# A change to a kernel

A Trainium2 kernel in raw Bass. Each change is traced through the code before it is run; then its result is given, and at the end why.

## The inputs

From the reference program:

~~~python
D_MODEL = 1024
BATCH = 1
SEQ = 256
DEPTH = 2
N_MEM = 256
XA_HEADS = 4
XA_HD = D_MODEL // XA_HEADS
W_A = D_MODEL
H_A = 8
HD_A = W_A // H_A
CONV_A = 4
C_RG = 8.0
W_B = D_MODEL // 2
POOL_WINDOWS = (2, 4, 8, 16)
G_B = len(POOL_WINDOWS)
HD_B = W_B // G_B
IN_AB = 2 * W_A + W_B
OUT_AB = W_A + W_B
CONV_C = 31
D_FF = 3 * D_MODEL
CONV_F = 3
EPS = 1e-6
N_EVEN = (DEPTH + 1) // 2
N_ODD = DEPTH // 2
DEPTH_2 = 1
HEAD_DIM = 64
BLOCK = 128
DIL_PATTERNS = ((128, 1), (512, 4), (2048, 16))
N_DIL_GROUPS = 3
DIL_HEADS_PER_GROUP = 8
DIL_HEADS = N_DIL_GROUPS * DIL_HEADS_PER_GROUP
DIL_WIDTH = DIL_HEADS * HEAD_DIM
DIL_MERGED = DIL_HEADS_PER_GROUP * HEAD_DIM
SWA_WINDOW = 128
SWA_Q_HEADS = 16
SWA_KV_HEADS = 2
SWA_Q_WIDTH = SWA_Q_HEADS * HEAD_DIM
SWA_KV_WIDTH = SWA_KV_HEADS * HEAD_DIM
IN_WIDTHS = (DIL_WIDTH, DIL_WIDTH, DIL_WIDTH, SWA_Q_WIDTH, SWA_KV_WIDTH, SWA_KV_WIDTH, D_MODEL, D_MODEL)
IN_WIDTH = sum(IN_WIDTHS)
MOE_GROUPS = 4
EXPERTS_PER_GROUP = 8
def setup_inputs(seed=0):
    out = dict(first_inputs(seed))
    for name, value in second_inputs(seed + 1).items():
        if name != "x":
            out[name + "_2"] = value
    return out
def setup_inputs(seed=0):
    import zlib
    import numpy as np
    out = dict(_drawn_inputs(seed))
    spreads = {}
    factors = {'a_gate_x_b': 8.0,
     'a_gate_a_b': 8.0,
     'c_norm': 8.501,
     'c_b_pw1': 14.597,
     'c_ln_b': 7.907,
     'c_b_pw2': 2.7,
     'xa_norm': 8.0,
     'xa_mem_norm': 6.512,
     'f_dw_b': 8.106,
     'b_group_2': 8.0,
     'b_router_2': 2.939,
     'c_dw_b': 8.0,
     'c_ln_g': 3.129}
    for name, (base, spread) in spreads.items():
        noise = np.random.default_rng([zlib.crc32(name.encode()), seed]).standard_normal(out[name].shape)
        drawn = base * np.exp(spread * noise) if base else spread * noise
        out[name] = __import__('jax').numpy.asarray(drawn.astype(out[name].dtype))
    for name, factor in factors.items():
        out[name] = (out[name] * factor).astype(out[name].dtype)
    return out
~~~

## The kernel

This version passes the check below. Parts that the changes do not touch are left out, as marked.

~~~python
from contextlib import ExitStack, contextmanager
import numpy as np
import concourse.bass as bass
from concourse import mybir
F32 = mybir.dt.float32
F32R = mybir.dt.float32r
ACT = mybir.ActivationFunctionType
ALU = mybir.AluOpType
AX = mybir.AxisListType
P = 128
T = 256
TT = T // P
D = 1024
KC = D // P
SLAB = 1024
EPS = 1e-6
NEG = -1e30
FF = 3 * D
FJ = FF // P
NE = 32
DE = 512
CAP = 64
PAIRS_E = NE // 2
EXPERT = 12
# ... lines 25 to 27 left out
EARLY_C = 5
XH = 4
POOLS = (2, 4, 8, 16)
# ... lines 31 to 37 stand in the diff
LEAD = 3
SLOPES_DIL = [2.0 ** (-8.0 * (h + 1) / 24) for h in range(24)]
SLOPES_SWA = [2.0 ** (-8.0 * (h + 1) / 16) for h in range(16)]
PHASES = [("abin", 20), ("gk", 12), ("v0", 8), ("about", 12), ("q0", 8), ("wo0", 8),
          ("f0", 3 * FJ), ("pw1", 16), ("k1", 8), ("cw", CW), ("v1", 8), ("pw2", 8), ("q1", 8), ("wo1", 8),
          ("f1", 3 * FJ), ("win", 62), ("brd", 4), ("brs", 8), ("wout", 8), ("moe", EXPERT * NE)]
S0, _n = {}, 0
for _name, _k in PHASES:
    S0[_name] = _n
# ... lines 47 to 81 left out
def before(m):
    return 3 * min(m, 4) + max(m - 4, 0)
# ... lines 84 to 127 left out
SHORT0, SHORT1 = -(-S0["win"] // RAW) * RAW, S0["moe"] // RAW * RAW
# ... lines 129 to 153 left out
class At:
    def __init__(self, base, step=0, i=None):
        self.base, self.step, self.i = base, step, i
    def __add__(self, k):
        return At(self.base + k, self.step, self.i)
    def of(self, f):
        a = f(self.base)
        if self.i is None:
            return a
        return self.i * (f(self.base + self.step) - a) + a
class Program:
    def __init__(self, eng, chain):
        self.eng, self.chain, self.count, self.last, self.before = eng, chain, {}, None, []
    def done(self, ins, sem=None):
        sem = self.chain if sem is None else sem
        if self.last is not None:
            self.before = self.before[-1:] + [(self.last, self.count[self.last.name])]
        ins.then_inc(sem, 1)
        base, k = self.count.get(sem.name, (None, 0))
        self.count[sem.name] = (base, k + 1)
        self.last = sem
    def fence(self, back=0):
        if self.last is not None:
            sem, (base, k) = self.before[-back] if back else (self.last, self.count[self.last.name])
            self.eng.wait_ge(sem, k if base is None else base + k)
    @contextmanager
    def loop(self, trips, raised, last):
        self.fence()
        before = {s.name: self.count.get(s.name, (None, 0))[1] for s in raised}
# ... lines 183 to 192 left out
def program(nc, stream, experts, cols_in, konst_in, masks_in, x_in, mem_in, router_in, out):
    ctx = ExitStack()
    with ctx:
        first_free = (nc.sbuf_base + 63) // 64 * 64
        def sb(name, where, at_kb, shape, dt=F32):
            return nc.alloc_sbuf_tensor_at(name, shape, dt, offset=first_free + OFF[where] + int(at_kb * KB))
        sems = {}
        def S(name):
            if name not in sems:
                sems[name] = ctx.enter_context(nc.semaphore(name))
            return sems[name]
        raw = sb("raw", "raw", 0, [P, RAW, SLAB])
        wh = sb("wh", "wh", 0, [P, SPLIT, SLAB], F32R)
        wl = sb("wl", "wl", 0, [P, SPLIT, SLAB], F32R)
        x = sb("x_res", "x", 0, [P, KC, T])
        ah = sb("ah", "ah", 0, [P, KC, T], F32R)
        al = sb("al", "al", 0, [P, KC, T], F32R)
        ax = sb("x_gained", "ah", 0, [P, KC, T])
        mh = sb("mh", "mh", 0, [P, KC, T], F32R)
        ml = sb("ml", "ml", 0, [P, KC, T], F32R)
        yh = sb("yh", "yh", 0, [P, 12, T], F32R)
        yl = sb("yl", "yl", 0, [P, 12, T], F32R)
        mem = sb("mem_t", "arena", 16, [P, KC, T])
        mem1 = sb("mem_t1", "arena", 34, [P, KC, T])
# ... lines 217 to 220 left out
        q_t = sb("q_t", "arena", 0, [P, KC, T])
        sq = sb("sq", "arena", 0, [P, KC, T])
        k_t = sb("k_t", "arena", 8, [P, KC, T])
        v_m = sb("v_m", "arena", 16, [P, TT, D])
        z = sb("z", "arena", 24, [P, 20, T])
        xr = sb("xr", "arena", 0, [P, KC, T])
        a_t = sb("a_t", "al", 0, [P, KC, T])
        pt = sb("pt", "arena", 24, [P, 2, TT, T])
        prob = sb("prob", "arena", 28, [P, 2, TT, T])
        hpad = sb("hpad", "arena", 24, [P, KC, T + CONV_C])
        shifted0 = sb("shifted0", "yh", 0, [P, EARLY_C, TURNS, T + CONV_C - TURNS + 1])
        shifted1 = sb("shifted1", "ah", 0, [P, KC - EARLY_C, TURNS, T + CONV_C - TURNS + 1])
        cv = sb("cv", "arena", 34, [P, KC, T])
        gpad = sb("gpad", "arena", 24, [P, 2, T + 2])
        cf = sb("cf", "arena", 27, [P, 2, T])
        uf = sb("uf", "arena", 29, [P, 2, T])
        hid = sb("hid", "arena", 31, [P, 2, T])
        q2 = sb("q2", "arena", 0, [P, 20, T])
        k2 = sb("k2", "arena", 20, [P, 13, T])
        v2 = sb("v2", "arena", 33, [P, TT, 1664])
# ... lines 241 to 273 stand in the diff
        slot_no = rk[:, KC * 36 + P:KC * 36 + P + CAP]
        place = sb("place", "konst", 2.5, [P, TT, NE])
        gates = sb("gates", "konst", 2.75, [P, TT, NE])
# ... lines 277 to 292 left out
        gain_squares = sb("gain_squares", "arena", 8, [P, KC, 32])
# ... lines 294 to 298 left out
        mem_rstd = sb("mem_rstd", "memr", 0, [P, T])
        pw = [ctx.enter_context(nc.psum_tensor(f"pw{n}", [P, 512], F32)) for n in range(4)]
# ... lines 301 to 309 left out
        raw_in = [S(f"raw_in{n}") for n in range(RAW)]
        moe_in = [S(f"moe_in{n}") for n in range(RING // 2)]
        early_in = [S(f"early_in{n}") for n in range(EXTRA // 2)]
# ... lines 313 to 316 left out
        sq_ready, stat_full, ms_ready = S("squares"), S("sums_full"), S("mean_square")
# ... lines 318 to 334 left out
        def wait_expert(eng, s):
            m = s + -S0["moe"]
            if m.base < EXTRA:
                eng.wait_ge(early_in[m.base // 2], 16)
            else:
                eng.wait_ge(moe_in[(m.base - EXTRA) % RING // 2], m.of(lambda n: 16 * ((n - EXTRA) // RING + 1)))
        def wait_slab(eng, s):
            eng.wait_ge(slab_done, s.of(lambda n: n + 1))
# ... lines 343 to 350 left out
        def wait_new_x(eng, phase, c):
            eng.wait_ge(acc_out, KC * ACCS[phase] + c + 1)
# ... lines 353 to 398 left out
        def _(sp):
            def load(s, d=None):
                b, d = s.base, d or s
                if b >= RAW:
                    was = s + -back_to_same(b)
                    if was.base < S0["moe"] and not unsplit(was.base):
                        wait_split(sp, was)
                    else:
                        wait_slab(sp, was)
                if b == SHORT1 + HALF:
                    sp.wait_ge(S("attn2_hi"), NH)
                src = stream[d.base] if d.i is None else \
                    stream[bass.ds(d.i * d.step + d.base, 1), :, :].rearrange("a p n -> (a p) n")
                sp.dma_start(raw[:, slot_of(b), :], src).then_inc(raw_in[slot_of(b)], 16)
            for half in range(2):
                sp.dma_start(x[:, 4 * half:4 * half + 4, :], x_in[:, 4 * half:4 * half + 4, :]).then_inc(x_landed[half], 16)
            for s in range(6 * RAW):
                load(At(s))
            def shift_out(lo, hi, dst, landed):
                n = T + CONV_C - TURNS + 1
                sp.wait_ge(S("glu_out"), hi)
                for turn in range(TURNS):
                    for b in range(P // 32):
                        sp.dma_start(dst[32 * turn:32 * turn + 32, :, b, :],
                                     hpad[32 * b:32 * b + 32, lo:hi, turn:turn + n]).then_inc(landed, 16)
            early, late = S0["cw"] // RAW - 6, -(-(S0["cw"] + CW) // RAW) + 1
            with sp.Fori(0, early) as i:
                for j in range(RAW):
                    load(At(6 * RAW + j, RAW, i))
            for s in range((early + 6) * RAW, late * RAW):
                load(At(s))
                if s == S0["k1"] + RAW - 4:
                    sp.wait_ge(S("conv_padding"), 1)
                    shift_out(0, EARLY_C, shifted0, S("shifted0_in"))
                if s == S0["k1"] + RAW + 1:
                    wait_slab(sp, At(S0["pw1"] + 15))
                    shift_out(EARLY_C, KC, shifted1, S("shifted1_in"))
            with sp.Fori(0, SHORT0 // RAW - late) as i:
                for j in range(RAW):
                    load(At(late * RAW + j, RAW, i))
# ... lines 439 to 451 stand in the diff
                return [EXPERT * p + k for k in range(8, EXPERT)]
            def load_experts(m, d):
# ... lines 454 to 476 stand in the diff
                    load_experts(At(n, 96, i), At(order[n // 2], 48, i))
            for n in range(376, 384, 2):
                load_experts(At(n), At(order[n // 2]))
            sp.wait_ge(S("overflow_known"), 1)
            over = sp.value_load(overflow[0:1, 0:1], min_val=0, max_val=1)
            with sp.If(over > 0):
                wait_slab(sp, At(NSLAB - 1))
                with sp.Fori(0, PAIRS_E) as i:
                    for e in range(2):
                        sp.wait_ge(S("dense_down"), i * 2 + (e + 1))
                        for j in range(EXPERT):
                            sp.dma_start(raw[:, j, :], experts[bass.ds(i * EXPERT + j, 1), :, e, :]
                                         .rearrange("a p n -> (a p) n")).then_inc(S("dense_in"), 16)
            for c in range(0, KC, 2):
                sp.wait_ge(S("x_final"), c + 2)
                sp.dma_start(out[:, c:c + 2, :], x[:, c:c + 2, :]).then_inc(S("out_done"), 16)
            sp.wait_ge(S("out_done"), 16 * KC // 2)
        @block.scalar
        def _(act):
            A = Program(act, S("scalar_chain"))
            def split(s):
                if s.base >= S0["moe"] or unsplit(s.base):
# ... lines 499 to 502 left out
                elif S0["q0"] <= s.base < S0["q0"] + SPLIT:
                    wait_slab(act, s + -(SPLIT + 12))
                elif s.base >= S0["gk"] + SPLIT:
                    wait_slab(act, s + -SPLIT)
                A.done(act.activation(wh[:, s.base % SPLIT, :], raw[:, slot_of(s.base), :], ACT.Copy), w_hi)
            def squares(src, ready, gain=None, name=None):
                if gain is not None:
                    for c in range(KC):
                        ready(c)
                        A.done(act.activation(ah[:, c, :], src[:, c, :], ACT.Copy, scale=gain_of(gain, c)), pair_hi)
                for c in range(KC):
                    ready(c)
                    A.done(act.activation(sq[:, c, :], src[:, c, :], ACT.Square), sq_ready)
            act.dma_start(cols[:], cols_in).then_inc(S("cols_in"), 16)
            act.dma_start(ident[:], konst_in[:, 0:P]).then_inc(S("const_in"), 16)
            act.wait_ge(S("constants"), 1)
            A.done(act.activation(sm[:, 127:128], mhalf[:, 0:1], ACT.Square))
            act.wait_ge(S("cols_in"), 16)
            for c in range(0, KC, 2):
# ... lines 522 to 526 left out
            squares(x, lambda c: None)
            act.wait_ge(S("mem_in"), 32)
            act.wait_ge(stat_full, 1)
            squares(mem, lambda c: None)
# ... lines 531 to 533 left out
            def mem_hi(l, c):
                act.wait_ge(S("mem_normed"), KC * l + c + 1)
                src = mem1 if l else mem
                A.done(act.activation(mh[:, c, :], src[:, c, :], ACT.Copy, scale=col(f"mem_norm{l}", c)), S("m_hi"))
# ... lines 538 to 656 left out
            squares(x, lambda c: wait_new_x(act, "about", c), "xa_norm0")
# ... lines 658 to 660 left out
            squares(x, lambda c: wait_new_x(act, "wo0", c), "f_norm0")
            glu("f0", FJ)
            squares(x, lambda c: wait_new_x(act, "f0", c), "c_norm")
# ... lines 664 to 692 left out
            squares(x, lambda c: wait_new_x(act, "pw2", c), "xa_norm1")
            cross(1)
            row_splits("wo1")
            squares(x, lambda c: wait_new_x(act, "wo1", c), "f_norm1")
            glu("f1", FJ)
            act.wait_ge(S("gain_squares"), 1)
            squares(x, lambda c: wait_new_x(act, "f1", c), "both")
            for n in range(46):
                split(At(S0["win"] + n + AHEAD))
            def turned_out2(m, g):
                act.wait_ge(S("a2_turned"), before(m) + g + 1)
                if before(m) + g >= 2:
                    act.wait_ge(S("a2_mixed"), before(m) + g - 1)
# ... lines 706 to 718 left out
            def mixed_out2(m):
                act.wait_ge(S("a2_mixed"), before(m + 1))
# ... lines 721 to 771 left out
            for c in range(KC):
                act.wait_ge(S("mixed"), c + 1)
                A.done(act.activation(yh[:, c, :], gt[:, c, :], ACT.Copy, scale=0.5), S("mixed_hi"))
                if c in (2, 4, 6):
                    split(At(S0["wout"] + c // 2 - 1 + AHEAD))
            for n in range(3, 5):
                split(At(S0["wout"] + n + AHEAD))
            squares(x, lambda c: wait_new_x(act, "wout", c))
            act.wait_ge(rstd_ready, NORMS["moe"] + 1)
            for j in range(4):
                act.wait_ge(S("h_turned"), j + 1)
                A.done(act.activation(htok_hi[:, j // 2, 512 * (j % 2):512 * (j % 2) + 512], pw[j][:, :], ACT.Copy,
                                      scale=rcol[:, j // 2:j // 2 + 1]), S("h_turned_hi"))
            def router_exps():
# ... lines 786 to 790 left out
                    act.wait_ge(S("expert_gap"), 1)
                    A.done(act.activation(rt[:, q, 2:3], rt[:, q, 3:4], ACT.Exp), S("expert_exp"))
            router_exps()
# ... lines 794 to 800 stand in the diff
                if h == 0:
                    wait_slab(act, At(gu_slab(p + 1) + 23, 96 if i is not None else 0, i) if p + 1 < PAIRS_E
                              else At(NSLAB - 1))
                A.done(act.activation(ye_hi[:, 512 * h:512 * h + 512], pw[2 + h][:, :], ACT.Copy), S("expert_out_hi"))
            def turned_out(p):
                act.wait_ge(S("hidden_turned"), (p + 1).of(lambda n: n))
                A.done(act.activation(ht[:], pw[2][:, :].rearrange("p (n s) -> p n s", n=4), ACT.Copy),
                       S("hidden_turned_out"))
            def back_out(p):
                act.wait_ge(S("slots_turned"), (p + 1).of(lambda n: n))
                A.done(act.activation(back[:, p.base % 2, :], pw[3][:, 0:T], ACT.Copy), S("slots_turned_out"))
            def period(p, i):
# ... lines 813 to 825 left out
                A.done(act.activation(silu[:], pw[0][:, :], ACT.Silu), S("silu"))
            for j in range(4):
                gather_out(At(j))
            moe_schedule(A, {S("expert_out_hi"): 8, S("hidden_turned_out"): 4, S("gathered_out"): 8,
                             S("slots_turned_out"): 4, S("silu"): 4}, S("silu"), period)
# ... lines 831 to 838 left out
            with act.If(over > 0):
                with act.Fori(0, NE) as i:
# ... lines 841 to 843 left out
                            .then_inc(S("dense_silu"), 1)
                    act.wait_ge(S("dense_turns"), i + 1)
                    for n in range(2):
                        act.activation(dense_turned[:, 2 * n:2 * n + 2, :],
                                       pw[n][:, :].rearrange("p (c t) -> p c t", c=2), ACT.Copy) \
                            .then_inc(S("dense_turned"), 1)
            squares(x, lambda c: wait_new_x(act, "moe", c))
        @block.gpsimd
        def _(pool):
            G = Program(pool, S("pool_chain"))
            def split(s):
                if s.base >= S0["moe"] or unsplit(s.base) or split_no(s.base) % 2 == 0:
                    return
                pool.wait_ge(w_hi, s.of(lambda n: split_no(n) + 1))
                G.done(pool.tensor_tensor(wl[:, s.base % SPLIT, :], raw[:, slot_of(s.base), :],
# ... lines 859 to 862 left out
            def rstd(name, dst=rcol, src=ms):
                pool.wait_ge(ms_ready, NORMS[name] + 1)
                G.fence()
                G.done(pool.tensor_tensor(dst, src, mhalf, ALU.pow), rstd_ready)
# ... lines 867 to 871 left out
            for n in range(20):
# ... lines 873 to 876 left out
                if n in (7, 10, 13, 16):
                    g = (n - 7) // 3
                    wait_emptied(pool, USE0["abin"] + g)
                    src = z[:, 16 + g, :]
                    for j in range(g + 1):
                        d, dst = 1 << j, t[2 + j % 2][:]
                        G.fence()
                        G.done(pool.tensor_copy(dst[:, 0:d], src[:, 0:d]))
                        G.done(pool.tensor_tensor(dst[:, d:T], src[:, d:T], src[:, 0:T - d], ALU.add))
                        src = dst
                    G.fence()
                    G.done(pool.tensor_tensor(src, src, inv[:, g, :], ALU.mult))
                    G.fence()
                    G.done(pool.tensor_tensor(z[:, 16 + g, :], src, z[:, 16 + g, :], ALU.subtract), S("pooled"))
# ... lines 891 to 953 left out
        def _(dve):
# ... lines 955 to 1055 left out
            def mem_lo(l, c):
                dve.wait_ge(S("m_hi"), KC * l + c + 1)
                src = mem1 if l else mem
# ... lines 1059 to 1339 left out
            for n in range(46):
# ... lines 1341 to 1360 left out
                for k in ([0, 1, 2] if n == 2 else [n] if n > 2 else []):
# ... lines 1362 to 1367 left out
                    elif k < 44:
                        if k % 4 == 3:
                            b = (k - 32) // 4
                            wait_slab(dve, At(S0["win"] + k))
# ... lines 1372 to 1377 left out
                    elif k == 45:
                        wait_slab(dve, At(S0["win"] + 45))
# ... lines 1380 to 1389 left out
            def gate_out(m, k):
                for phase, n in FILLS[m][k:k + 1]:
                    wait_slab(dve, At(S0["win"] + n))
# ... lines 1393 to 1396 left out
            def masked(m, g):
                kind = HEADS2[m][0]
                dve.wait_ge(S("a2_scores"), before(m) + g + 1)
                if 2 <= m < 6:
                    dve.wait_ge(S("a2_turned"), before(m - 1))
                elif m >= 8:
                    dve.wait_ge(S("a2_turned"), before(m - 3))
# ... lines 1404 to 1438 left out
            wait_split(dve, At(SHORT0 - 1))
# ... lines 1440 to 1539 left out
            def h_by_token_lo(j):
# ... lines 1541 to 1552 left out
            dve.wait_ge(rstd_ready, NORMS["moe"] + 1)
# ... lines 1554 to 1603 left out
            def y_lo(pp, h):
                dve.wait_ge(S("expert_out_hi"), pp.of(lambda n: 2 * n + h + 1))
# ... lines 1606 to 1608 left out
            def period(p, i):
# ... lines 1610 to 1620 left out
                dve.wait_ge(S("silu"), (pp + 1).of(lambda n: n))
                if p:
                    dve.wait_ge(S("hidden_turned"), pp.of(lambda n: n))
                dve.wait_ge(S("slot_gates"), (pp + 1).of(lambda n: 2 * n))
                V.done(dve.scalar_tensor_tensor(hide[:], silu[:], slot_gate[:, p % 2:p % 2 + 1], pw[1][:, :], ALU.mult, ALU.mult),
                       S("hidden_done"))
            moe_schedule(V, {S("expert_out_lo"): 8, S("hidden_done"): 4, S("slot_gates"): 8, S("onehot"): 4},
# ... lines 1628 to 1634 left out
            with dve.If(over > 0):
# ... lines 1636 to 1643 left out
                with dve.Fori(0, NE) as i:
# ... lines 1645 to 1651 left out
            take_sums("moe")
# ... lines 1653 to 1660 left out
        def _(pe):
            def tile3(dst, s, n, hi, lo, start, stop, **kw):
                w = slice(n * P, n * P + P)
                pe.matmul(dst, wh[:, s.base % SPLIT, w], hi, start=start, stop=False, **kw)
                pe.matmul(dst, wl[:, s.base % SPLIT, w], hi, start=False, stop=False, **kw)
                return pe.matmul(dst, wh[:, s.base % SPLIT, w], lo, start=False, stop=stop, **kw)
            def tile1(dst, s, n, src, start, stop, **kw):
                return pe.matmul(dst, raw[:, slot_of(s.base), n * P:n * P + P], src, start=start, stop=stop, **kw)
            def sq_sums(name, bank=0, weights=None):
                for c in range(KC):
                    pe.wait_ge(sq_ready, KC * sq_no(name) + max(c, 2 * bank + 1) + 1)
                    rows = slice(32 * (c % 4), 32 * (c % 4) + 32)
                    last = pe.matmul(acc[bank][rows, 0:T], ones[:, 0:32] if weights is None else weights[:, c, :],
                                     sq[:, c, :], start=(c < 4), stop=(c >= 4),
                                     skip_group_check=True)
                last.then_inc(stat_full, 1)
            def norm_column(name, bank=0):
                pe.wait_ge(parts_ready, NORMS[name] + 1)
                for q in range(TT):
                    last = pe.matmul(acc[bank][:, q:q + 1], parts_of(name)[:, q * P:q * P + P], ones[:, 0:1], start=True, stop=True)
                last.then_inc(col_full, 1)
            def norm_spread(name, bank=0):
                pe.wait_ge(diag_ready, TT * spread_no(name))
                for q in range(TT):
                    last = pe.matmul(acc[bank][:, T + q * P:T + q * P + P], ones[:], diag[:, q, :], start=True, stop=True)
# ... lines 1686 to 1699 left out
            def col_phase(name, n, hi, lo, ready=None, hook=None, straight=None, s_off=0, u_off=0):
# ... lines 1701 to 1703 left out
                for k in range(straight):
                    if u0 + k >= 4:
                        wait_emptied(pe, u0 + k - 4)
                    col_slab(At(s0 + k), u0 + k, hi, lo, None, ready if k == 0 else None)
                    if hook:
                        hook(k)
                if n > straight:
                    with pe.Fori(0, (n - straight) // 4) as i:
                        for j in range(straight, straight + 4):
                            col_slab(At(s0 + j, 4, i), u0 + j, hi, lo, i * 4 + (v0 + j - 3))
            def lead(phase, name, pair):
# ... lines 1715 to 1717 left out
                def lows(n):
                    for k in range(KC):
                        if n == 0:
                            pe.wait_ge(pair_lo, KC * PAIRS[pair] + k + 1)
                        last = pe.matmul(pw[(u0 + n) % 4][:, 0:T], w_at(wh, n, k), al[:, k, :], start=False,
# ... lines 1723 to 1766 left out
            def value_slab(s, kk, banks, hi, lo, between=None):
                wait_split(pe, s)
                slot = s.base % SPLIT
# ... lines 1770 to 1981 left out
            col_phase("k1", 8, mh, ml, lambda k: pe.wait_ge(S("m_lo"), KC + k + 1))
# ... lines 1983 to 1999 left out
            for q in range(TT):
                wait_emptied(pe, u + q - 4)
                dst, slot, tk = pw[(u + q) % 4][:, 0:P], s.base % SPLIT, slice(q * P, q * P + P)
# ... lines 2003 to 2020 left out
            def branch_slab(phase, n, inside=None):
                if n == 0 and phase == "brd":
                    pe.wait_ge(acc_out, KC * ACCS[phase])
                    pe.wait_ge(S("a2_masked"), 2 * before(5))
                pe.wait_ge(S("attn2_lo"), n + (5 if phase == "brs" else 1))
                def taken(c):
                    if phase == "brs" and n == 0 and c % 2 == 0:
                        pe.wait_ge(acc_out, KC * (ACCS["brs"] - 1) + c + 2)
# ... lines 2029 to 2032 left out
            def scores(m, g):
                kind = HEADS2[m][0]
                if m == 5:
                    pe.wait_ge(S("a2_pt"), 2 * before(4))
                elif 2 <= 3 * m + g and m < 4:
                    pe.wait_ge(S("a2_masked"), 2 * (3 * m + g - (2 if g == 2 else 1 if g == 0 else 3) + 1))
                elif m >= 4:
                    pe.wait_ge(S("a2_masked"), 2 * before(m))
# ... lines 2041 to 2046 left out
                last.then_inc(S("a2_scores"), 1)
            def turn2(m, g):
                pe.wait_ge(S("a2_prob"), 4 * m + 4)
                if m < 4:
                    if before(m) + g:
                        pe.wait_ge(S("a2_pt"), 2 * (before(m) + g))
# ... lines 2053 to 2060 left out
            def mix2(m, g):
                kind, G_ = HEADS2[m][0], groups(m)
                pe.wait_ge(S("a2_pt"), 2 * (before(m) + g + 1))
# ... lines 2064 to 2072 left out
            drain(USE0["win"] + 41)
            pe.wait_ge(acc_out, KC * ACCS["brd"])
            pe.wait_ge(rstd_b_ready, NORMS["final"] + 1)
            for m in range(NH + 1):
# ... lines 2077 to 2093 left out
                elif m == 4:
# ... lines 2095 to 2106 left out
                elif m == 5:
# ... lines 2108 to 2116 left out
            for n in range(KC):
                pe.wait_ge(S("mixed_lo"), n + 1)
                row_slab(At(S0["wout"] + n), n, n == 0, n == KC - 1, wout_of)
            pe.wait_ge(S("router_gained"), 1)
            def router(c):
                wait_new_x(pe, "wout", c)
                for q in range(TT):
                    last = pe.matmul(acc[1][:, 64 * q:64 * q + 36], x[:, c, q * P:q * P + P], rw[:, c, :],
                                     start=(c == 0 and q == 0), stop=(c == KC - 1), skip_group_check=True)
                return last
            for c in range(4):
                router(c)
            sq_sums("moe")
            router(4)
            router(5)
            norm_column("moe")
            router(6)
            router(7).then_inc(S("router_full"), 1)
            pe.wait_ge(S("h_ready"), KC)
            pe.wait_ge(S("attn2_lo"), NH)
            for j in range(4):
                for n in range(4):
                    last = pe.transpose(pw[j][:, n * P:n * P + P],
                                        hf[:, 4 * (j % 2) + n, (j // 2) * P:(j // 2) * P + P], ident[:])
                last.then_inc(S("h_turned"), 1)
# ... lines 2142 to 2150 left out
            def gather_part(j, part, first, last):
                for n in range(2):
                    c = 2 * (j % 4) + n
                    for q in range(TT):
                        ins = pe.matmul(gather_bank(j)[:, n * T:n * T + T], part[:, q, c * P:c * P + P],
                                        onehot[:, j // 4 % 2, q, :], start=(first and n == 0 and q == 0),
                                        stop=(last and q == 1), skip_group_check=True)
                return ins
            def gather(j):
                gather_part(j.base, htok_hi, True, False)
                gather_part(j.base, htok_lo, False, True).then_inc(S("gathered"), 1)
            def both(s, stationary, bank, first, last):
                wait_expert(pe, s)
                for h in range(2):
                    for e in range(2):
                        rows = slice(CAP * e, CAP * e + CAP)
                        ins = pe.matmul(pw[bank + h][rows, :], stationary(e),
                                        expert_pair(s.base - S0["moe"])[:, e, 512 * h:512 * h + 512], start=first, stop=last,
# ... lines 2169 to 2171 left out
            def turn(p):
                pe.wait_ge(S("hidden_done"), (p + 1).of(lambda n: n))
                for c in range(DE // P):
                    last = pe.transpose(pw[2][:, c * P:c * P + P], hide[:, c * P:c * P + P], ident[:])
                last.then_inc(S("hidden_turned"), 1)
            def turn_slots(p):
                w = slice(2 * CAP * (p.base % 2), 2 * CAP * (p.base % 2) + 2 * CAP)
                hot = [onehot[:, p.base // 2 % 2, q, w].bitcast(F32) for q in range(TT)]
# ... lines 2180 to 2186 left out
            def zero_sums(first):
                for c in range(KC):
                    last = pe.matmul(acc_of(c), zeros[:, 0:P], zeros[:], start=(first and c % 2 == 0),
                                     stop=not first, skip_group_check=True)
                return last
            def scatter(p, i):
                pp = per_trip(p, i)
                ending = p == PAIRS_E - 1
                if not ending:
                    pe.wait_ge(S("expert_out_lo"), pp.of(lambda n: 2 * n + 2))
                pe.wait_ge(S("slots_turned_out"), (pp + 1).of(lambda n: n))
                for c in range(KC):
                    if ending and c % 4 == 0:
                        pe.wait_ge(S("expert_out_lo"), 2 * p + 1 + c // 4)
                    for part in (ye_hi, ye_lo):
                        last = pe.matmul(acc_of(c), part[:, c * P:c * P + P], back[:, p % 2, :],
                                         start=False, stop=(p == PAIRS_E - 1 and part is ye_lo),
# ... lines 2204 to 2207 left out
            def down(p, s0, i):
                for k in range(DE // P):
                    both(At(s0 + 2 * k, 96 if i is not None else 0, i),
                         lambda e: ht[:, k, CAP * e:CAP * e + CAP], 2, k == 0, k == DE // P - 1)
            def period(p, i):
# ... lines 2213 to 2215 left out
                if p and p % 2 == 0:
                    pe.wait_ge(S("gathered_out"), pp.of(lambda n: 2 * n + 4))
                for k in range(KC):
# ... lines 2219 to 2225 stand in the diff
                        else:
                            pe.wait_ge(S("gathered_out"), 6)
# ... lines 2228 to 2232 left out
                    if k == 3 and p < 14:
                        if p % 2 == 0:
                            pe.wait_ge(S("onehot"), pp.of(lambda n: n + 4))
# ... lines 2236 to 2255 left out
            pe.wait_ge(S("zeros"), 1)
            pe.wait_ge(S("h_turned_hi"), 4)
            pe.wait_ge(S("onehot"), 2)
            for j in range(4):
                if j == 3:
                    pe.wait_ge(S("overflow_known"), 1)
                gather_part(j, htok_hi, True, False)
            for j in range(4):
                pe.wait_ge(S("h_turned_lo"), 2 if j < 2 else 4)
                gather_part(j, htok_lo, False, True).then_inc(S("gathered"), 1)
            period(0, None)
            period(1, None)
            with pe.Fori(0, 3) as i:
# ... lines 2269 to 2273 left out
            pe.wait_ge(S("expert_out_lo"), 2 * last_p)
# ... lines 2275 to 2280 left out
            with pe.If(over > 0):
# ... lines 2282 to 2284 left out
                with pe.Fori(0, NE) as i:
                    pe.wait_ge(S("dense_in"), i * (16 * EXPERT) + 16 * EXPERT)
                    for q in range(TT):
                        for h in range(2):
                            for k in range(KC):
                                last = pe.matmul(pw[2 * q + h][:, :], dense_h[:, k, q * P:q * P + P],
                                                 raw[:, k, 512 * h:512 * h + 512], start=(k == 0), stop=(k == KC - 1))
                    last.then_inc(S("dense_products"), 1)
                    pe.wait_ge(S("dense_hidden"), i * 2 + 2)
                    for c in range(DE // P):
# ... lines 2295 to 2299 left out
                    for k in range(DE // P):
                        for c in range(KC):
                            last = pe.matmul(acc_of(c), raw[:, 8 + k, c * P:c * P + P], dense_turned[:, k, :],
                                             start=False, stop=False, skip_group_check=True)
                    last.then_inc(S("dense_down"), 1)
                last = zero_sums(False)
                last.then_inc(S("dense_down"), 1)
            sq_sums("out")
            norm_column("out")
            norm_spread("out")
def heads_at(kind, h, g):
    if kind == "d":
        n = 8 * g + h
        return n // 2, n // 2, 64 * (n % 2)
# ... lines 2314 to 2316 left out
def _col_slabs(w):
    k, n = w.shape
    return w.reshape(k // P, P, n // P, P).transpose(2, 1, 0, 3).reshape(n // P, P, SLAB)
def _row_slabs(w):
    return w.reshape(-1, P, SLAB)
def _value_slabs(w):
    return w.reshape(4, 2, P, -1, 512).transpose(3, 0, 2, 1, 4).reshape(-1, P, SLAB)
def _glu_slabs(g, u, d, J):
    out = np.empty((3 * J, P, SLAB), np.float32)
# ... lines 2326 to 2330 left out
def _conv_slabs(w):
    out = np.zeros((CW, TURNS, 32, STEPS, P // 32, 32), np.float32)
# ... lines 2333 to 2337 left out
    return out.reshape(CW, P, SLAB)
# ... lines 2339 to 2341 left out
def _layout(i):
    a = {k: np.asarray(v) for k, v in i.items()}
    w_in = a["ab_w_in"][0]
    gates = np.zeros((4, P, SLAB), np.float32)
# ... lines 2346 to 2350 left out
    gates_keys = np.concatenate([gates[:, None], _col_slabs(a["xa_wk"][0]).reshape(4, 2, P, SLAB)], 1)
    gates_keys = gates_keys.reshape(12, P, SLAB)
    pw1 = _col_slabs(a["c_w_pw1"][0])
    pw1 = np.stack([pw1[:8], pw1[8:]], 1).reshape(16, P, SLAB)
# ... lines 2355 to 2358 left out
    win = [_col_slabs(qd), _col_slabs(kd), _col_slabs(qs), _value_slabs(vd), _col_slabs(ks), _col_slabs(vs),
# ... lines 2360 to 2366 left out
    experts = np.concatenate([both, a["w_e_down_2"][0].reshape(NE, DE // P, P, SLAB)], 1)
    experts = experts.reshape(PAIRS_E, 2, EXPERT, P, SLAB).transpose(0, 2, 3, 1, 4).reshape(-1, P, 2, SLAB)
# ... lines 2369 to 2426 left out
~~~

## The check

Each version is built for the chip and then run in the instruction-level simulator with its race detector on. The run must end, and the outputs must be finite and agree with the reference within bounds. A version can fail by a data race, a semaphore race, a deadlock, NaN or inf, wrong values, a read of memory that it has not written, or a refusal by the build. The simulator fills memory that was never written with NaN and refuses most reads of bytes that still belong to an earlier tile. The race detector takes semaphore waits and drains, with what follows from them, as order. Queue order serves between TensorE's matmuls and transposes, except in the row-tile case below; on another engine it does not order a compute instruction's write after an earlier compute instruction's read, whatever the distance. It also counts as data races, when nothing orders them, two engines on one PSUM bank and 32-partition quadrant, reads included; two matmuls from different row tiles of one tiling mode into one bank and quadrant; and two Pool instructions in which different Q7 cores both read or both write the same 16 partitions, the cores being counted from each operand's start partition. A wait on an engine's compute instruction covers its earlier compute instructions. Most reads of SBUF or PSUM bytes last written under another tensor's name are refused, padding included.

## Change 1, to the kernel above

~~~diff
--- before.py
+++ after.py
@@ -31,7 +31,7 @@
 RAW = 12
 HALF = RAW // 2
 RING = 32
-EXTRA = 4
+EXTRA = 8
 SPLIT = 4
 AHEAD = 3
 LEADS = ("xa0", "f0", "c", "xa1", "f1", "mix")
@@ -241,33 +241,38 @@
         gt = sb("gt", "mh", 0, [P, 16, T])
         sc = sb("sc", "raw", 24, [P, 2, 2, 3, 3 * P])
         pt2 = sb("pt2", "raw", 42, [P, 4, 3 * P])
-        hf = sb("hf", "arena", 8, [P, KC, T])
-        htok_hi = sb("h_by_token_hi", "arena", 0, [P, TT, D], F32R)
-        htok_lo = sb("h_by_token_lo", "arena", 16, [P, TT, D], F32R)
-        onehot = sb("onehot", "arena", 24, [P, 2, TT, 4 * CAP], F32R)
-        silu = sb("silu", "arena", 28, [P, DE])
-        hide = sb("hidden_e", "arena", 30, [P, DE])
-        ht = sb("hidden_turned", "arena", 32, [P, DE // P, 2 * CAP])
-        back = sb("slots_to_tokens", "arena", 34, [P, 2, T], F32R)
-        ye_hi = sb("expert_out_hi", "arena", 36, [P, D], F32R)
-        ye_lo = sb("expert_out_lo", "arena", 40, [P, D], F32R)
-        zeros = sb("zeros", "arena", 44, [P, T], F32R)
-        xg = sb("gathered", "ah", 0, [P, 2, KC, 4, CAP])
+        htok_hi = sb("h_by_token_hi", "mh", 0, [P, TT, D], F32R)
+        htok_lo = sb("h_by_token_lo", "ml", 0, [P, TT, D], F32R)
+        silu = sb("silu", "arena", 8, [P, DE])
+        hide = sb("hidden_e", "arena", 10, [P, DE])
+        hf = sb("hf", "arena", 12, [P, KC, T])
+        ht = sb("hidden_turned", "arena", 28, [P, DE // P, 2 * CAP])
+        back = sb("slots_to_tokens", "arena", 30, [P, 2, T], F32R)
+        ye_hi = sb("expert_out_hi", "al", 0, [P, D], F32R)
+        ye_lo = sb("expert_out_lo", "al", 4, [P, D], F32R)
+        xg = [sb(f"gathered{n}", "arena", (12, 33)[n], [P, KC, 4, CAP]) for n in range(2)]
+        onehot = sb("onehot", "arena", 41, [P, 2, TT, 4 * CAP], F32R)
+        zeros = sb("zeros", "arena", 45, [P, T], F32R)
         dense_h = sb("dense_h", "wh", 0, [P, KC, T])
         dense_silu = sb("dense_silu", "arena", 0, [P, TT, DE])
         dense_hid = sb("dense_hidden", "arena", 4, [P, TT, DE])
         dense_turned = sb("dense_turned", "arena", 16, [P, DE // P, T])
-        early_e = sb("early_e", "memr", 0, [P, EXTRA, SLAB])
-        ring_m = sb("ring_m", "mh", 0, [P, 4, SLAB])
+        early_e = sb("early_e", "memr", 0, [P, 4, SLAB])
+        early_y = sb("early_y", "al", 0, [P, 2, SLAB])
+        early_h = sb("early_h", "arena", 8, [P, 6, SLAB])
+        ring_q = sb("ring_q", "arena", 0, [P, 2, SLAB])
+        ring_k = sb("ring_k", "arena", 20, [P, 2, SLAB])
+        ring_a = sb("ring_a", "ah", 0, [P, 2, SLAB])
         ring_y = sb("ring_y", "yh", 0, [P, 6, SLAB])
         ring_w = sb("ring_w", "wh", 0, [P, 8, SLAB])
-        ring_h = sb("ring_h", "arena", 8, [P, 2, SLAB])
         idle = max(HALF, S0["moe"] - SHORT1)
-        ring2 = [raw[:, n:n + 2, :] for n in range(idle, RAW, 2)] + [ring_m[:, n:n + 2, :] for n in range(0, 4, 2)] + \
-            [raw[:, n:n + 2, :] for n in range(0, idle, 2)] + [ring_y[:, n:n + 2, :] for n in range(0, 6, 2)] + \
-            [ring_w[:, n:n + 2, :] for n in range(0, 8, 2)] + [ring_h[:, 0:2, :]]
+        early_places = [early_e[:, 0:2, :], early_e[:, 2:4, :], early_y[:, 0:2, :], early_h[:, 0:6:5, :]]
+        ring2 = [ring_q[:, 0:2, :], ring_k[:, 0:2, :], ring_a[:, 0:2, :]] + \
+            [raw[:, n:n + 2, :] for n in range(idle, RAW, 2)] + [raw[:, n:n + 2, :] for n in range(0, idle, 2)] + \
+            [ring_y[:, n:n + 2, :] for n in range(0, 6, 2)] + [ring_w[:, n:n + 2, :] for n in range(0, 8, 2)]
+        RAW_AT = 6
         def expert_pair(n):
-            return early_e[:, n:n + 2, :] if n < EXTRA else ring2[(n - EXTRA) % RING // 2]
+            return early_places[n // 2] if n < EXTRA else ring2[(n - EXTRA) % RING // 2]
         rk = sb("router_konst", "konst", 0.5, [P, KC * 36 + P + CAP])
         rw = rk[:, 0:KC * 36].rearrange("p (k n) -> p k n", k=KC)
         until = rk[:, KC * 36:KC * 36 + P]
@@ -439,13 +444,29 @@
             for s in range(SHORT0, SHORT0 + 2 * RAW):
                 load(At(s))
             wait_emptied(sp, USE0["win"] + 16)
-            for n in range(0, EXTRA, 2):
+            for n in range(0, 4, 2):
                 sp.dma_start(expert_pair(n), experts[n // 2]).then_inc(early_in[n // 2], 16)
-            with sp.Fori(0, (SHORT1 - SHORT0) // RAW - 2) as i:
+            def load_early(n):
+                sp.dma_start(expert_pair(n), experts[n // 2]).then_inc(early_in[n // 2], 16)
+            def load_ring(n):
+                sp.dma_start(expert_pair(n), experts[n // 2]).then_inc(moe_in[(n - EXTRA) // 2], 16)
+            with sp.Fori(0, (SHORT1 - SHORT0) // RAW - 4) as i:
                 for j in range(RAW):
                     load(At(SHORT0 + 2 * RAW + j, RAW, i))
-            for s in range(SHORT1, S0["moe"]):
+            for s in range(SHORT1 - 2 * RAW, S0["moe"]):
                 load(At(s))
+                if s == S0["brd"]:
+                    sp.wait_ge(S("a2_scores"), before(4))
+                    load_early(6)
+                if s == S0["brd"] + 1:
+                    load_ring(EXTRA)
+                if s == S0["brd"] + 2:
+                    load_ring(EXTRA + 2)
+                if s == S0["brs"] + 2:
+                    wait_slab(sp, At(S0["win"] + 61))
+                    load_early(4)
+                if s == S0["brs"] + 3:
+                    load_ring(EXTRA + 4)
             def inputs_at(p):
                 return [EXPERT * p + k for k in range(8)]
             def outputs_at(p):
@@ -454,23 +475,19 @@
                 n = (m.base - EXTRA) % RING
                 if m.base >= RING + EXTRA:
                     wait_slab(sp, m + (S0["moe"] - RING + 1))
-                elif n == 0:
+                elif n == RAW_AT:
                     sp.wait_ge(S("attn2_hi"), NH)
-                elif n == RAW - idle:
-                    sp.wait_ge(S("mixed_lo"), KC)
-                elif RAW - idle + 4 <= n < RAW + 4:
-                    for slot in (n - (RAW - idle) - 4, n - (RAW - idle) - 3):
+                elif RAW_AT + RAW - idle <= n < RAW_AT + RAW:
+                    for slot in (n - RAW_AT - (RAW - idle), n - RAW_AT - (RAW - idle) + 1):
                         wait_split(sp, At(max(s for s in range(S0["moe"]) if slot_of(s) == slot)))
-                elif n == RAW + 4:
+                elif n == RAW_AT + RAW:
                     wait_slab(sp, At(S0["moe"] - 1))
-                elif n == RING - 2:
-                    sp.wait_ge(S("h_turned"), 4)
                 src = experts[d.base] if d.i is None else \
                     experts[bass.ds(d.i * d.step + d.base, 1), :, :, :].rearrange("a p e n -> (a p) e n")
                 sp.dma_start(expert_pair(m.base), src).then_inc(moe_in[n // 2], 16)
             order = [d for p in range(PAIRS_E) for d in inputs_at(p)
                      + (outputs_at(p - 1) if p else [])] + outputs_at(PAIRS_E - 1)
-            for n in range(EXTRA, 88, 2):
+            for n in range(EXTRA + RAW_AT, 88, 2):
                 load_experts(At(n), At(order[n // 2]))
             with sp.Fori(0, 3) as i:
                 for n in range(88, 184, 2):
@@ -794,7 +811,7 @@
             def gather_out(j):
                 act.wait_ge(S("gathered"), (j + 1).of(lambda n: n))
                 k = 2 * (j.base % 4)
-                A.done(act.activation(xg[:, j.base // 4 % 2, k:k + 2, :, :],
+                A.done(act.activation(xg[j.base // 4 % 2][:, k:k + 2, :, :],
                                       gather_bank(j.base)[:, :].rearrange("p (k e s) -> p k e s", k=2, e=4),
                                       ACT.Copy), S("gathered_out"))
             def y_hi(p, i, h):
@@ -2219,7 +2236,7 @@
                     if p == 0 and k % 2 == 0:
                         pe.wait_ge(S("gathered_out"), k // 2 + 1)
                     both(At(gu_slab(p) + 2 * k, 96 if i is not None else 0, i),
-                         lambda e: xg[:, p // 2 % 2, k, 2 * (p % 2) + e, :], 0, k == 0, k == KC - 1)
+                         lambda e: xg[p // 2 % 2][:, k, 2 * (p % 2) + e, :], 0, k == 0, k == KC - 1)
                     if k == 1 and p >= 1:
                         if p >= 2:
                             pe.wait_ge(S("expert_out_lo"), pp.of(lambda n: 2 * n - 2))
~~~

### Trace

1. Hunks in order.
 - Constants: `EXTRA` goes from 4 to 8, so `early_in` has 4 semaphores and expert slabs 0..7 are early.
 - Buffers: `htok_hi`/`htok_lo` go to `mh`/`ml`, `ye_hi`/`ye_lo` to `al`, `xg` becomes two tensors, and the arena is repacked. New expert places are `early_y`, `early_h`, `ring_q`, `ring_k` and `ring_a`. `ring_m` and `ring_h` go, `ring2` is reordered and `RAW_AT = 6` appears.
 - SP stream: two fewer loop trips, with straight loads carrying hooks `load_early` and `load_ring`.
 - `load_experts`: thresholds are now counted from `RAW_AT`; the waits on `mixed_lo` and `h_turned` go.
 - ACT `gather_out` and PE `period` index `xg` as a list.

2. Slab numbers. Taking CW = 8 (the slab shape gives one slab per channel chunk), `win` starts at 276, `brd` at 338, `brs` at 342, `wout` at 350 and `moe` at 358. SHORT0 = 276, SHORT1 = 348, `idle` = max(6, 10) = 10. The loop now runs 6 - 4 = 2 trips, slabs 300..323, and the straight part 324..357. No slab is missed or doubled: 276..299, 300..323, 324..357. All five hook slabs (338, 339, 340, 344, 345) lie in the straight part.

3. Ring count. `ring2` has 3 + 1 + 5 + 3 + 4 = 16 pairs, that is RING = 32 slabs. n = 0, 2, 4 are `ring_q`, `ring_k`, `ring_a`; n = 6 is raw 10..11; n = 8..16 is raw 0..9; n = 18..22 is `yh`; n = 24..30 is `wh`. In `load_experts`, n == 6 waits for `attn2_hi`; `RAW_AT + RAW - idle` = 8 gives slots n - 8 and n - 7, so 0..9; n == 18 waits for the last `wout` slab and, by SP order, covers `wh`. The straight loop begins at 8 + 6 = 14, n = 6, after `load_ring` has issued 8, 10 and 12. `wait_expert` takes `(m.base - EXTRA) % RING // 2`, the same index as `moe_in[(n - EXTRA) // 2]`. The later `wait_slab(sp, m + (S0["moe"] - RING + 1))` has +1, so it asks for the second slab of the pair last held there. These counts agree.

4. Arena map in KB: `ring_q` 0..8, `silu` 8..10, `hide` 10..12, `hf` and later `xg[0]` 12..20, `ring_k` 20..28, `ht` 28..30, `back` 30..32, `xg[1]` 33..41, `onehot` 41..45, `zeros` 45..46. The `early_h` slice `0:6:5` takes slabs 0 and 5, at 8..12 and 28..32. The old code reached 45; `v2` (33 + 13 KB) already reaches 46.

5. Do the early loads overwrite attention operands? `q2` is 0..20 and `k2` 20..33. For kind "d", n = 8g + h is at most 23, so chunks 0..11 are used: `q2` 0..12 and `k2` 20..32. SP runs `sp.wait_ge(S("a2_scores"), before(4))`, and before(4) = 12 counts every dilated score product, 4 heads pairs by 3 groups. `a2_scores` is raised by the matmul itself (`last.then_inc`), so those reads have finished. `ring_q`, `ring_k` and both pieces of `early_h` lie inside the freed 0..12 and 20..32. Closed for `q2` and `k2`.

6. `al` and `ah`: SP waits for slab 337 (`win` + 61), the last one before `brd`, and then loads `early_y` and `ring_a`. The printed reads of `ah`/`al` are for the projections; other users lie in left-out lines. `ye_hi` later overwrites `early_y`: `y_hi` waits at h == 0 for `gu_slab(p + 1) + 23`, far past slab 5. Closed. `silu` and `hide` follow the gate and up products of pair 0, which read slabs 6 and 7, so `early_h` slab 0 is free then. `back` hangs on where `turn_slots(0)` is called, which is left out.

7. `htok_hi`/`htok_lo` over `gt` (16 KB over `mh` and `ml`): `htok_hi` is written after `h_turned`, which PE raises after all `wout` slabs, which waited for `mixed_lo`. The readers of `gt` are finished. `xg[0]` over `hf`: `gather_out` waits for `gathered`, later than the transposes of `hf` on PE. The list indexing matches in both hunks. Closed.

8. Who else writes arena 0..8 between the `ring_q` load and its read? The declaration `sq = sb("sq", "arena", 0, [P, KC, T])` is 8 × 256 × 4 = 8192 bytes at arena 0. `ring_q = sb("ring_q", "arena", 0, [P, 2, SLAB])` is 2 × 1024 × 4 = 8192 bytes at the same place. After the `wout` splits ACT runs `squares(x, lambda c: wait_new_x(act, "wout", c))`, whose body writes `sq[:, c, :]` for c = 0..7. Does this come after the load and before the read?

9. Load: `load_ring(EXTRA)` is issued by SP right after slab 339 (`brd` + 1). It fills `ring_q` with expert slabs 8 and 9 and raises `moe_in[0]` by 16. Read: PE in `period(0, None)` at k = 4 takes `expert_pair(8)` = `ring2[0]` = `ring_q`, after `wait_expert`. The squares need `acc_out` of `wout`; slab 350 onward is loaded by SP only after the `load_ring` issue, so the squares follow the issue. They precede `sq_sums("moe")`, which precedes `period(0)`. So the square write falls between load and use on every schedule, in all 8 KB.

10. Is the order of DMA write and ACT write at least fixed? The only printed waits on `moe_in[0]` are PE's, the first at k = 4 of period 0. The ACT path to the squares is `acc_out`, from the `wout` products, which wait on `raw_in` and `mixed_lo`, not on `moe_in[0]`. The Trainium skill says that two DMAs on one queue are not ordered in completion, and that only the full semaphore count shows data landed. The two writes are likely unordered: a data race. The `sq_sums("moe")` reads of `sq` are then likely unordered with the DMA write too.

11. Was this overlap in the old layout? There arena 0..8 held `htok_hi`, written by ACT after `rstd_ready` of the moe norm and so after `sq_sums` had read `sq`; no expert slab lay at arena 0. So the fault is new.

12. Beyond the likely race, if the DMA lands first, PE at k = 4 would read bytes last written under the name `sq`, a refused read, but that comes later than the ACT write. `ring_k`, `ring_a` and the early places meet no such printed writer: this `squares` call has no gain, so it leaves `ah` alone.

13. Weighing: the `sq`/`ring_q` collision is on every schedule and is met first as an ACT write unordered with an SP DMA write. The refused read at k = 4 ranks second, wrong values third. The forecast is a data race.

Verdict before the run: it fails with a data race (chance of passing: 4 in 100).

### Result

The version read memory that it had not written, or went out of bounds.

~~~text
RuntimeError: Attempt to read data for sbuf tensor ring_q_109 (id: 66) accessed memory that's potentially conflicting with
  - sq_67 (line 198, 
~~~

## Trying a fix

Steps 8 to 10 found this fault: the refused tensor `ring_q_109` shares arena 0..8 KB with `sq_67`, named beside line 198. The message is cut after that line number. A repair must issue `load_ring(EXTRA)` after `sq_sums("moe")` has finished with `sq`.

~~~diff
--- before.py
+++ after.py
@@ -459,6 +459,4 @@
                     sp.wait_ge(S("a2_scores"), before(4))
                     load_early(6)
-                if s == S0["brd"] + 1:
-                    load_ring(EXTRA)
                 if s == S0["brd"] + 2:
                     load_ring(EXTRA + 2)
@@ -489,4 +487,7 @@
                      + (outputs_at(p - 1) if p else [])] + outputs_at(PAIRS_E - 1)
             for n in range(EXTRA + RAW_AT, 88, 2):
+                if n == EXTRA + RING:
+                    sp.wait_ge(S("h_turned"), 4)
+                    load_ring(EXTRA)
                 load_experts(At(n), At(order[n // 2]))
             with sp.Fori(0, 3) as i:
~~~

`h_turned` at 4 follows `sq_sums("moe")` in PE order, so the DMA comes after every write and read of `sq` there. It is issued before slab 40 waits for slab 9, and all `wout` loads are already issued, so no deadlock is visible. `moe_in[0]` keeps its count. The risk is a left-out writer over `ring_k` or `ring_a`, which PE reads only after `ring_q`, or a race the refusal hid. Chance of passing: 72 in 100.

The patched version passed the check.

The pass confirms that moving the `ring_q` load behind `h_turned` removes the refusal; it was not run on a chip. This cures the fault, and gives up only that pair's prefetch during attention. "Steps 8 to 10 found this fault" is loose on kind: the refused read stands in step 12. "A repair must issue `load_ring(EXTRA)` after `sq_sums("moe")`" is false: sending these squares to other free bytes would also serve.

## Why change 1 failed

The check's own rule decides: "Most reads of SBUF or PSUM bytes last written under another tensor's name are refused". Before the change no expert slab lay at arena 0. The one expert pair in the arena, `ring_h` at 8 KB, was loaded behind `sp.wait_ge(S("h_turned"), 4)`, a wait that the change removed.

A chip could give wrong results (not run): with the load landed first, squares serve as expert weights.

The trace in hindsight. The place was right (steps 8 and 9); the forecast was wrong in step 13, which put a data race first. Step 10 does not hold: before the squares, ACT's `split` calls wait for the full `raw_in` counts of later `wout` loads, which SP issues on the same queue and which also run on all 16 DMA engines, and by the skill's DMA page each engine's increment lands after that engine's earlier writes. The run ended with the refused read instead, and the message reports no race.

What did not need that question stood in steps 9 and 12: ACT's write falls between issue and use, so with the load landed first PE's read is the refused one. Step 13 ranked it second. In the patched version the load is issued after `h_turned` has reached 4, behind both the squares and their sums.

To carry over. When a prefetch is moved earlier into reused SBUF, list every tensor that shares those bytes and is still read or written between the load's issue and its use. If such a write surely falls between, and its engine has already waited for the full count of a later load of the same queue that runs on all 16 DMA engines, weigh the refused read ahead of a race that rests on DMA completion order.
